# A change to a kernel

A Trainium2 kernel in Tile. Each change is traced through the code before it is run; then its result is given, and at the end why.

## The inputs

From the reference program:

~~~python
D_MODEL = 1024
BATCH = 1
SEQ = 256
DEPTH = 2
GRID_W = 64
CTX_LEN = 256
EPS = 1e-6
CHUNK = 64
F32 = jnp.float32
NA_HEAD_DIM = 64
NA_WIDTH = D_MODEL // 2
NA_HEADS = NA_WIDTH // NA_HEAD_DIM
WIN_ROWS = 8
WIN_COLS = 16
COL_BLOCK = 16
HG_WIDTH = D_MODEL // 2
HG_HEAD_DIM = 128
HG_HEADS = HG_WIDTH // HG_HEAD_DIM
EVEN_IN = 3 * NA_WIDTH + 5 * HG_WIDTH
EVEN_MIX = NA_WIDTH + HG_WIDTH
SSD_INNER = 2 * D_MODEL
SSD_HEAD_DIM = 64
SSD_HEADS = SSD_INNER // SSD_HEAD_DIM
SSD_GROUPS = 4
SSD_STATE = 128
SSD_CONV = 3
SSD_XBC = SSD_INNER + 2 * SSD_GROUPS * SSD_STATE
SSD_IN = SSD_INNER + SSD_XBC + 2 * SSD_HEADS
D_FF = ((8 * D_MODEL // 3 + 127) // 128) * 128
FFN_CONV = 3
N_EVEN = (DEPTH + 1) // 2
N_ODD = DEPTH // 2
kernel_name = 'hybrid_natten_hgrn2_ssd_prefix_dit'
~~~

The reference program's inputs, by name, type and shape:

~~~text
x: float32 [1, 256, 1024]
c: float32 [1, 1024]
ctx: float32 [1, 256, 1024]
c_ctx: float32 [1024]
w_mod: float32 [2, 1024, 6144]
b_mod: float32 [2, 6144]
norm_mix: float32 [2, 1024]
norm_ffn: float32 [2, 1024]
ffn_w_up: float32 [2, 1024, 5632]
ffn_conv_w: float32 [2, 3, 2816]
ffn_conv_b: float32 [2, 2816]
ffn_w_down: float32 [2, 2816, 1024]
hy_w_in: float32 [1, 1024, 4096]
hy_w_out: float32 [1, 1024, 1024]
na_q_gain: float32 [1, 64]
na_k_gain: float32 [1, 64]
na_rpb: float32 [1, 8, 15, 31]
hg_out_gain: float32 [1, 128]
hg_lb_fwd: float32 [3, 512]
hg_lb_bwd: float32 [3, 512]
ssd_w_in: float32 [1, 1024, 5184]
ssd_conv_w: float32 [1, 3, 3072]
ssd_conv_b: float32 [1, 3072]
ssd_dt_bias_fwd: float32 [1, 32]
ssd_dt_bias_bwd: float32 [1, 32]
ssd_a_log_fwd: float32 [1, 32]
ssd_a_log_bwd: float32 [1, 32]
ssd_d: float32 [1, 32]
ssd_norm_gain: float32 [1, 2048]
ssd_w_out: float32 [1, 2048, 1024]
~~~

## The kernel

This version passes the check below. Parts that the changes do not touch are left out, as marked.

~~~python
from contextlib import ExitStack, nullcontext
import numpy as np
import concourse.bass as bass
import concourse.tile as tile
from concourse import mybir
F32 = mybir.dt.float32
F32R = mybir.dt.float32r
I32 = mybir.dt.int32
U8 = mybir.dt.uint8
AF = mybir.ActivationFunctionType
ALU = mybir.AluOpType
AX = mybir.AxisListType
P = 128
T = 512
S = 256
NK = 8
D_FF = 2816
NFF = D_FF // P
FF_CHUNKS = ((0, 8), (8, 7), (15, 7))
EPS = 1e-6
NEG = -1e30
STREAMS = (0, 1)
BATCH = 4
def cust(ap, off, dims):
    return bass.AP(tensor=ap.tensor, offset=ap.offset + off,
                   ap=[list(ap.ap[0])] + [list(d) for d in dims])
def mod_cols(g, kt):
    if g == 0:
        return kt, 8 + kt
    if g == 2:
        return 24 + kt, 32 + kt
    i = (16 if kt < 4 else 40) + 2 * (kt % 4)
    return i, i + 1
class Net:
    def __init__(self, tc, ctx, ins, out):
        self.tc, self.nc, self.ctx, self.i, self.out = tc, tc.nc, ctx, ins, out
        nc = self.nc
        pool = lambda name, bufs, **kw: ctx.enter_context(tc.tile_pool(name=name, bufs=bufs, **kw))
# ... lines 39 to 46 left out
        def load(name, shape, dt=F32, eng=None):
            t = c.tile(shape, dt, name=f"c_{name}")
            (eng or nc.scalar).dma_start(t, ins[name])
            return t
        self.cc = load("cc", [P, NK, 2], eng=nc.sync)
        self.ident = load("ident", [P, P])
        self.gains = load("gains", [P, 4, NK])
        self.bmod = load("bmod", [P, 2, 48])
        self.h = self.main.tile([P, NK, T], F32, name="h")
        self.ones = c.tile([P, P], F32, name="ones")
        nc.vector.memset(self.ones, 1.0)
        self.eps = c.tile([P, 1], F32, name="eps")
        nc.vector.memset(self.eps, EPS)
        self.c15 = c.tile([P, 1], F32, name="c15")
        nc.vector.memset(self.c15, 1.5)
        self.modT = c.tile([P, 2, 48, 2], F32, name="modT")
        self.A = c.tile([P, 2, 2, NK, 2], F32, name="A")
        self.pending, self.loaded, self.open = [], [], None
        s = c.tile([P, NK, 38], F32, name="silu_c")
# ... lines 66 to 69 left out
    def load_params(self):
        self.small = self.load("small", [P, 32])
        self.fconv = self.load("fconv", [P, 2, NFF, 4])
        self.sconv = self.load("sconv", [P, 24, 4])
    def act_set(self, n, after):
        with self.tc.issue_after(after.ins):
            self.nc.scalar.add_instruction(mybir.InstLoadActFuncSet(
                name=self.nc.get_next_instruction_name(), act_func_set_id=n, engine=mybir.EngineType.Activation,
                ins=[], outs=[]))
    def nm(self, s):
        self.n += 1
        return f"{s}_{self.n}"
    def ps_a(self):
        return self.psA.tile([P, T], F32, tag="a", name=self.nm("a"))
    def ps_s(self):
        return self.psS.tile([P, T], F32, tag="s", name=self.nm("s"))
    def ps_b(self, tag="b"):
        if self.ps0:
            return self.ps0.tile([P, T], F32, tag=tag, bufs=2 if tag == "b" else 1, name=self.nm(tag))
        return self.psB.tile([P, T], F32, tag="b", name=self.nm("b"))
    def open_psum(self, start):
        if start:
            self.es0 = ExitStack()
            self.ps0 = self.es0.enter_context(self.tc.tile_pool(name="ps0", bufs=1, space=bass.MemoryType.PSUM))
        else:
            self.es0.close()
            self.ps0 = None
            self.psB = self.ctx.enter_context(self.tc.tile_pool(name="psB", bufs=3, space=bass.MemoryType.PSUM))
    def wsplit(self, src, shape):
        nc = self.nc
        n = shape[1] * shape[2]
        raw = self.w.tile([P, 1024], F32, tag="raw", bufs=4, name=self.nm("raw"))[:, :n]
        nc.sync.dma_start(raw.rearrange("p (a b) -> p a b", a=shape[1]), src)
        hi = self.w.tile([P, 1024], F32R, tag="whi", bufs=4, name=self.nm("whi"))[:, :n]
        lo = self.w.tile([P, 1024], F32R, tag="wlo", bufs=4, name=self.nm("wlo"))[:, :n]
        nc.scalar.copy(hi, raw)
        nc.vector.tensor_tensor(out=lo, in0=raw, in1=hi.bitcast(F32), op=ALU.subtract)
        v = lambda t: t.rearrange("p (a b) -> p a b", a=shape[1])
        return v(hi), v(lo)
    def mm3(self, ps, whi, wlo, xhi, xlo, first, last):
        mm = self.nc.tensor.matmul
        mm(ps, whi, xlo, start=first, stop=False)
        mm(ps, whi, xhi, start=False, stop=False)
        mm(ps, wlo, xhi, start=False, stop=last)
    def proj(self, ps, src, xhi, xlo, k0=0, nk=NK, first=True, last=True, toks=slice(0, T)):
        whi, wlo = self.wsplit(src, [P, nk, P])
        for k in range(nk):
            self.mm3(ps, whi[:, k, :], wlo[:, k, :], xhi[:, k0 + k, toks], xlo[:, k0 + k, toks],
                     first and k == 0, last and k == nk - 1)
    def proj_tm(self, pss, srcs, xhi, xlo, tiles, width):
        kb = 1024 // width
        for b, src in enumerate(srcs):
            whi, wlo = self.wsplit(src, [P, kb, width])
            for kk in range(kb):
                k = b * kb + kk
                for ps, tt in zip(pss, tiles):
                    tok = slice(tt * P, (tt + 1) * P)
                    mm = self.nc.tensor.matmul
                    mm(ps, xhi[:, k, tok], wlo[:, kk, :], start=(k == 0), stop=False)
                    mm(ps, xhi[:, k, tok], whi[:, kk, :], start=False, stop=False)
                    mm(ps, xlo[:, k, tok], whi[:, kk, :], start=False, stop=(k == NK - 1))
    def mod_load(self, l, g, k0, n, m, pool=None, bufs=3):
        w = (pool or self.w).tile([P, NK, 2 * P], F32, tag="wm", bufs=bufs, name=self.nm("wm"))
        self.nc.sync.dma_start(w, self.i["wmod"][l, g, k0 + m])
        return w, l, g, k0, n, m
    def mod_block(self, w, l, g, k0, n, m):
        nc = self.nc
        if m == 0:
            self.mps = self.ps_b("m")
        ps = self.mps
        for k in range(NK):
            j = k % 4
            nc.tensor.matmul(ps[32 * j:32 * j + 32, :2 * P], self.silu_c[:, k, 6 - 2 * m:38 - 2 * m], w[:, k, :],
                             start=(m == 0 and k < 4), stop=(m == n - 1 and k >= 4))
        if m < n - 1:
            return None
        rows = self.w.tile([P, 2 * P], F32, tag="mrow", bufs=1, name=self.nm("mrow"))
        nc.vector.tensor_copy(rows, ps[:, :2 * P])
        return ps, rows, l, g, k0, n
    def mod_finish(self, ps, rows, l, g, k0, n):
# ... lines 150 to 154 left out
        res = self.w.tile([P, 2, 8], F32, tag="mres", bufs=2, name=self.nm("mres"))[:, :, :2 * n]
        nc.vector.tensor_reduce(out=res, in_=cust(ps, 2 * P, [[P, 2], [1, 2 * n], [32, 4]]), axis=AX.X, op=ALU.add)
        dst = cust(self.modT[:, l, i0, :], 0, [[2 * dc, 2], [2 * dm, n], [1, 2]])
        bias = cust(self.bmod[:, l, i0:i0 + 1], 0, [[dc, 2], [dm, n], [0, 2]])
# ... lines 159 to 164 left out
    def queue(self, l, groups, size):
        self.pending += [(l, g, k0, size, m) for g in groups for k0 in range(0, NK, size) for m in range(size)]
        self.fetch()
    def fetch(self):
        while self.pending and len(self.loaded) < 3:
            self.loaded.append(self.mod_load(*self.pending.pop(0)))
    def flush(self):
        if self.open:
            self.mod_finish(*self.open)
            self.open = None
    def bg(self, n=1, after=None):
        for _ in range(n):
            self.flush()
            if self.loaded:
                with self.tc.issue_after(after.ins) if after else nullcontext():
                    self.open = self.mod_block(*self.loaded.pop(0))
                self.fetch()
    def mod_now(self, *a):
        self.mod_finish(*self.mod_block(*self.mod_load(*a)))
    def mod(self, l, chunk, k, s):
        return self.modT[:, l, chunk * 8 + k, s:s + 1]
    def rsqrt(self, out, ps, n):
        self.nc.scalar.activation(out, ps, AF.Ln, bias=self.eps, scale=1.0 / n)
        self.nc.scalar.activation(out, out, AF.Exp, scale=-0.5)
    def rsqrt_few(self, y, x, n, pool):
        nc = self.nc
        c = y.shape[-1]
        v, t = (pool.tile([P, 4], F32, tag=g, bufs=1, name=self.nm(g))[:, :c] for g in ("rsv", "rst"))
        nc.vector.tensor_scalar(out=v, in0=x, scalar1=1.0 / n, scalar2=EPS, op0=ALU.mult, op1=ALU.add)
        yi = y.bitcast(I32)
        nc.vector.tensor_scalar(out=yi, in0=v.bitcast(I32), scalar1=1, scalar2=None, op0=ALU.logical_shift_right)
        nc.vector.tensor_scalar(out=yi, in0=yi, scalar1=-1.0, scalar2=float(0x5F3759DF), op0=ALU.mult, op1=ALU.add)
        for _ in range(3):
            nc.vector.tensor_tensor(out=t, in0=y, in1=y, op=ALU.mult)
            nc.vector.scalar_tensor_tensor(out=t, in0=t, scalar=-0.5, in1=v, op0=ALU.mult, op1=ALU.mult)
            nc.vector.scalar_tensor_tensor(out=y, in0=t, scalar=1.5, in1=y, op0=ALU.add, op1=ALU.mult)
    def sumsq(self, k, tok):
        nc = self.nc
        n = tok.stop - tok.start
        if k == 0:
            self.acc = self.w.tile([P, T], F32, tag="nacc", bufs=1, name=self.nm("nacc"))[:, :n]
            nc.scalar.activation(self.acc, self.h[:, k, tok], AF.Square)
            return
        sq = self.w.tile([P, T], F32, tag="nsq", bufs=1, name=self.nm("nsq"))[:, :n]
        nc.scalar.activation(sq, self.h[:, k, tok], AF.Square)
        nc.vector.tensor_tensor(out=self.acc, in0=self.acc, in1=sq, op=ALU.add)
    def norm_r(self, n, meanwhile=None):
        nc = self.nc
        nt = n // P
        ps = self.ps_b()
        for b in range(nt):
            last = nc.tensor.matmul(ps[:, b:b + 1], self.acc[:, b * P:(b + 1) * P], self.ones[:, 0:1], start=True, stop=True)
        if meanwhile:
            meanwhile(last)
        r = self.w.tile([P, 4], F32, tag="nr", bufs=1, name=self.nm("nr"))[:, :nt]
        self.rsqrt_few(r, ps[:, :nt], 1024, self.w)
        pr = self.ps_b()[:, :n]
        for b in range(nt):
            nc.tensor.matmul(pr[:, b * P:(b + 1) * P], r[:, b:b + 1].to_broadcast([P, P]), self.ident, start=True, stop=True)
        return pr
    def first_norm(self, p):
        nc = self.nc
        ps = self.ps_b()
        tile_ = lambda tag, bufs: p.tile([P, T], F32, tag=tag, bufs=bufs, name=self.nm(tag))
        acc = None
        for k in range(NK):
            if k % 2 == 0:
                nc.sync.dma_start(self.h[:, k:k + 2], self.i["xT"][:, k:k + 2])
            sq = tile_("fsq", 4)
            if k == NK - 1:
                nc.vector.tensor_tensor(out=sq, in0=self.h[:, k], in1=self.h[:, k], op=ALU.mult)
            else:
                last = nc.scalar.activation(sq, self.h[:, k], AF.Square)
            if 3 <= k < 6:
                nc.vector.tensor_tensor(out=sq, in0=sq, in1=acc, op=ALU.add)
            acc = sq
            if not 2 <= k < 5:
                nc.tensor.matmul(ps, self.ones, sq, start=(k == 0), stop=(k == NK - 1))
        self.act_set(6, last)
        r, t = tile_("fr", 1), tile_("ft", 1)
        self.rsqrt(r, ps, 1024)
        nc.scalar.activation(t, r, AF.Square)
        nc.vector.scalar_tensor_tensor(out=t, in0=ps, scalar=1024 * EPS, in1=t, op0=ALU.add, op1=ALU.mult)
        nc.scalar.activation(t, t, AF.Identity, scale=-0.5 / 1024, bias=self.c15)
        nc.vector.tensor_tensor(out=r, in0=r, in1=t, op=ALU.mult)
        return r
    def norm_u(self, l, which, k, r, xhi, xlo, streams, pool, balance=True):
        nc = self.nc
        lo_t = streams[0] * S
        toks = slice(lo_t, (streams[-1] + 1) * S)
        n = toks.stop - toks.start
        t = pool.tile([P, T], F32, tag="nt", bufs=2, name=self.nm("nt"))[:, :n]
        if balance:
            nc.vector.tensor_tensor(out=t, in0=self.h[:, k, toks], in1=r, op=ALU.mult)
        for s in streams:
            tok, rel = slice(s * S, (s + 1) * S), slice(s * S - lo_t, s * S - lo_t + S)
            a, sh = self.A[:, l, which, k, s:s + 1], self.mod(l, (0, 3)[which], k, s)
            if balance:
                nc.scalar.activation(t[:, rel], t[:, rel], AF.Identity, bias=sh, scale=a)
                continue
            nc.vector.scalar_tensor_tensor(out=t[:, rel], in0=self.h[:, k, tok], scalar=a, in1=r[:, rel],
                                           op0=ALU.mult, op1=ALU.mult)
            u = nc.scalar.activation(xhi[:, k, tok], t[:, rel], AF.Identity, bias=sh)
            nc.vector.scalar_tensor_tensor(out=xlo[:, k, tok], in0=t[:, rel], scalar=sh, in1=xhi[:, k, tok].bitcast(F32),
                                           op0=ALU.add, op1=ALU.subtract)
        return self.split_to(xhi[:, k, toks], xlo[:, k, toks], t) if balance else u
    def norm_mod(self, l, which, xhi, xlo, streams, pool):
        self.bg(2)
        r = self.norm_r(S * len(streams), lambda i: self.bg(2, i))
        for k in range(NK):
            self.norm_u(l, which, k, r, xhi, xlo, streams, pool, False)
    def residual(self, l, chunk, n, ps, streams, final=False):
        for s in streams:
            off = s * S if len(streams) == 2 else 0
            self.nc.vector.scalar_tensor_tensor(
                out=self.h[:, n, s * S:(s + 1) * S], in0=ps[:, off:off + S], scalar=self.mod(l, chunk, n, s),
                in1=self.h[:, n, s * S:(s + 1) * S], op0=ALU.mult, op1=ALU.add)
        if final:
            self.sumsq(n, slice(streams[0] * S, (streams[-1] + 1) * S))
    def split_to(self, hi, lo, src):
        c = self.nc.scalar.copy(hi, src)
        self.nc.vector.tensor_tensor(out=lo, in0=src, in1=hi.bitcast(F32), op=ALU.subtract)
        return c
    def conv3(self, out, ps, cw, nseq):
        nc = self.nc
        nc.scalar.activation(out, ps, AF.Identity, bias=cw[:, 3:4], scale=cw[:, 1:2])
        o = out.rearrange("p (s t) -> p s t", s=nseq)
        a = ps.rearrange("p (s t) -> p s t", s=nseq)
        nc.vector.scalar_tensor_tensor(out=o[:, :, 1:], in0=a[:, :, :S - 1], scalar=cw[:, 0:1], in1=o[:, :, 1:],
                                       op0=ALU.mult, op1=ALU.add)
        nc.vector.scalar_tensor_tensor(out=o[:, :, :S - 1], in0=a[:, :, 1:], scalar=cw[:, 2:3],
                                       in1=o[:, :, :S - 1], op0=ALU.mult, op1=ALU.add)
    def ffn(self, l, streams, xhi, xlo, last):
        nc, tc = self.nc, self.tc
        n = S * len(streams)
        toks = slice(streams[0] * S, (streams[-1] + 1) * S)
        with tc.tile_pool(name=f"ffn{l}", bufs=1) as p:
            self.norm_mod(l, 1, xhi, xlo, streams, p)
            for c, (f0, nf) in enumerate(FF_CHUNKS):
                hh = p.tile([P, NK, n], F32R, tag="hh", name=self.nm("hh"))
                hl = p.tile([P, NK, n], F32R, tag="hl", name=self.nm("hl"))
                for j in range(nf):
                    f = f0 + j
                    pa, pv = self.ps_a()[:, :n], self.ps_s()[:, :n]
                    self.proj(pa, self.i["wup"][l, f], xhi, xlo, toks=toks)
                    self.proj(pv, self.i["wup"][l, NFF + f], xhi, xlo, toks=toks)
                    if not last and f % 2 == 1 and f < 8:
                        self.bg()
                    if f == (1 if last else 9):
                        self.flush()
                    t = p.tile([P, n], F32, tag="t", bufs=2, name=self.nm("t"))
                    self.conv3(t, pa, self.fconv[:, l, f, :], len(streams))
                    nc.scalar.activation(t, t, AF.Gelu_apprx_tanh)
                    nc.vector.tensor_tensor(out=t, in0=t, in1=pv, op=ALU.mult)
                    self.split_to(hh[:, j, :], hl[:, j, :], t)
                for m in range(NK):
                    ps = self.ps_a()[:, :n]
                    self.proj(ps, self.i["wdn"][l, m, :, f0:f0 + nf], hh, hl, nk=nf, toks=slice(0, n))
                    self.residual(l, 5, m, ps, streams, not last and c == len(FF_CHUNKS) - 1)
                    if last and c == len(FF_CHUNKS) - 1:
                        nc.scalar.dma_start(self.out[:, m, :], self.h[:, m, S:T])
    def hgrn_consts(self, p):
        nc = self.nc
        x = p.tile([P, 2, 3, 4], F32, name="lbx")
        nc.scalar.dma_start(x, self.i["hg_lb"])
        m = p.tile([P, 2, 4], F32, name="lbm")
        nc.vector.tensor_tensor(out=m, in0=x[:, :, 0], in1=x[:, :, 1], op=ALU.max)
        nc.vector.tensor_tensor(out=m, in0=m, in1=x[:, :, 2], op=ALU.max)
        nc.vector.tensor_tensor(out=x, in0=x, in1=m.unsqueeze(2).to_broadcast([P, 2, 3, 4]), op=ALU.subtract)
        nc.scalar.activation(x, x, AF.Exp)
        o = p.tile([P, 2, 4], F32, name="lbo")
        lb = p.tile([P, 2, 4], F32, name="lb")
        nc.vector.tensor_tensor(out=o, in0=x[:, :, 1], in1=x[:, :, 2], op=ALU.add)
        nc.vector.tensor_tensor(out=m, in0=o, in1=x[:, :, 0], op=ALU.add)
        nc.vector.reciprocal(m, m)
        nc.vector.tensor_tensor(out=lb, in0=x[:, :, 0], in1=m, op=ALU.mult)
        nc.vector.tensor_tensor(out=o, in0=o, in1=m, op=ALU.mult)
        return lb, o
    def hgrn_pair(self, pr, xhi, xlo, p, lb, om, first=None):
        nc = self.nc
        win = self.i["win0"]
        W2 = 2 * T
        q, gate = self.h[:, 2 * pr:2 * pr + 2], self.h[:, 4 + 2 * pr:6 + 2 * pr]
        Q = p.tile([P, 2, 2, T], F32, tag="Q", bufs=2, name=self.nm("Q"))
        K = p.tile([P, 2, 2, T], F32, tag="K", bufs=2, name=self.nm("K"))
        f = p.tile([P, 2, 2, T], F32, tag="f", bufs=1, name=self.nm("f"))
        v = p.tile([P, 4, 2, P], F32, tag="v", bufs=2, name=self.nm("v"))
# ... lines 352 to 375 left out
        pv = [(self.ps_a() if b < 3 else self.ps_s())[:, 0:256] for b in range(4)]
        self.proj_tm(pv, [self.i["wi0"][pr, b] for b in range(2)], xhi, xlo, range(4), 256)
        self.bg(2)
        for tt in range(4):
            nc.scalar.copy(v[:, tt].rearrange("p a b -> p (a b)"), pv[tt])
        att = p.tile([P, 2, 2, 2, S], F32, tag="att", bufs=1, name=self.nm("att"))
        attc = p.tile([P, 8, 32], F32, tag="attc", bufs=1, name=self.nm("attc"))
# ... lines 383 to 392 left out
        for m in (0, 1, 2, 4, 8, 16, 32, 64):
            lev = m.bit_length()
            if m < 32:
                kc = p.tile([P, 2, T], F32, tag="kc", bufs=2, name=self.nm("kc"))
# ... lines 397 to 446 left out
        for hh in range(2):
# ... lines 448 to 454 left out
        for hh in range(2):
# ... lines 456 to 461 left out
        kT = p.tile([P, 2, 2, 2, P], F32, tag="kT", bufs=1, name=self.nm("kT"))
        Sx = p.tile([P, 2, 2, P], F32, tag="Sx", bufs=1, name=self.nm("Sx"))
# ... lines 464 to 476 left out
        for hh in range(2):
            ps = self.ps_b()
            for st in STREAMS:
# ... lines 480 to 483 left out
                if st == 1:
                    for d in (0, 1):
                        nc.tensor.matmul(o, Sx[:, d, hh], Q[:, 1 - d, hh, S:T], start=False, stop=(d == 1))
            y = self.h[:, 4 + 2 * pr + hh]
            sq = p.tile([P, T], F32, tag="sq", bufs=2, name=self.nm("sq"))
            last = nc.scalar.activation(sq, ps, AF.Square)
            if hh == 0:
                self.act_set(6, last)
# ... lines 492 to 497 left out
    def attention(self, xhi, xlo, mhi, mlo, p):
        nc = self.nc
        win = self.i["win0"]
        va = p.tile([P, 4, T], F32, name="va")
        pv = [self.ps_a() if b < 3 else self.ps_s() for b in range(4)]
        self.proj_tm(pv, [self.i["wv0"][b] for b in range(4)], xhi, xlo, range(4), 512)
        self.bg(3)
        for tt in range(4):
            last = nc.scalar.copy(va[:, tt], pv[tt])
        self.act_set(6, last)
        def heads(i):
            qs = p.tile([P, 2, T], F32R, tag="qs", bufs=2, name=self.nm("qs"))
            ks = p.tile([P, 2, T], F32R, tag="ks", bufs=2, name=self.nm("ks"))
            kl = p.tile([P, T], F32R, tag="kl", bufs=2, name=self.nm("kl"))
            for dst, base, col in ((qs, 0, 0), (ks, 4, 1)):
# ... lines 513 to 515 left out
                sq = p.tile([P, T], F32, tag="sq", bufs=2, name=self.nm("sq"))
# ... lines 517 to 520 left out
                t = p.tile([P, T], F32, tag="rt", bufs=2, name=self.nm("rt"))
# ... lines 522 to 536 left out
        def mix(i, qs, ks, kl):
            for st in (0, 1):
# ... lines 539 to 541 left out
                for e in range(2):
                    hd, rows = 2 * i + e, slice(64 * e, 64 * e + 64)
                    pT = p.tile([P, 4, S], F32, tag="pT", bufs=3, name=self.nm("pT"))
                    pTs.append(pT)
                    for qt in range(2):
# ... lines 547 to 550 left out
                        if st == 1:
                            bias = p.tile([P, S], F32, tag="bias", bufs=3, name=self.nm("bias"))
                            nc.sync.dma_start(bias, self.i["bias"][hd, qt])
                            nc.vector.tensor_tensor(out=ps[:, S:], in0=ps[:, S:], in1=bias, op=ALU.add)
                        sm = p.tile([P, 4], F32, tag="sm", bufs=4, name=self.nm("sm"))
                        nc.vector.tensor_reduce(out=sm[:, 0:1], in_=ps, axis=AX.X, op=ALU.max, negate=True)
                        pr = p.tile([P, T], F32, tag="pr", bufs=3, name=self.nm("pr"))[:, :w]
# ... lines 558 to 576 left out
    def hybrid(self, xhi, xlo):
        nc, tc = self.nc, self.tc
        with ExitStack() as es:
            p0 = es.enter_context(tc.tile_pool(name="hy0", bufs=1))
            self.open_psum(True)
            first = [self.ps_a() if n < 3 else self.ps_s() for n in range(5)]
            with tc.tile_pool(name="nm0", bufs=1) as p:
# ... lines 584 to 588 left out
                for k in range(NK):
# ... lines 590 to 593 left out
                    u = self.norm_u(0, 0, k, r, xhi, xlo, STREAMS, p, False)
                    last = u if k == 2 else last
                    for n in range(7):
                        self.mm3(first[n], whi[:, n], wlo[:, n], xhi[:, k], xlo[:, k], k == 0, k == NK - 1)
            with tc.issue_after(last.ins):
                self.load_params()
                self.masks = p0.tile([P, 5, 32], U8, name="masks")
                self.id32 = p0.tile([P, 32], F32, name="id32")
                nc.scalar.dma_start(self.id32, self.i["id32"])
                self.blk2 = p0.tile([P, P], F32, name="blk2")
                nc.scalar.dma_start(self.blk2, self.i["blk2"])
                with tc.tile_pool(name="mkw", bufs=1) as p:
                    mf = p.tile([P, 5, 32], F32, name="mf")
# ... lines 607 to 609 left out
            self.qkg = p0.tile([P, 2], F32, name="qkg")
# ... lines 611 to 613 left out
            with tc.tile_pool(name="hg", bufs=1) as p:
                for pr in range(2):
                    self.hgrn_pair(pr, xhi, xlo, p, lb, om, first if pr == 0 else None)
            p = es.enter_context(tc.tile_pool(name="na", bufs=1))
            mhi = p.tile([P, 4, T], F32R, name="mhi")
            mlo = p.tile([P, 4, T], F32R, name="mlo")
# ... lines 620 to 626 left out
            for n in range(NK):
                ps = self.ps_a()
                whi, wlo = self.wsplit(self.i["wo0"][n], [P, NK, P])
                for c, k in enumerate((4, 5, 6, 7, 0, 1, 2, 3)):
                    hi, lo = (xhi, xlo) if k >= 4 else (mhi, mlo)
                    self.mm3(ps, whi[:, k], wlo[:, k], hi[:, k], lo[:, k], c == 0, c == 7)
                self.residual(0, 2, n, ps, STREAMS, True)
    def ssd(self, xhi, xlo):
        nc, tc = self.nc, self.tc
        with ExitStack() as es:
            with tc.tile_pool(name="nm1", bufs=1) as pn:
                self.norm_mod(1, 0, xhi, xlo, STREAMS, pn)
            keep = es.enter_context(tc.tile_pool(name="dec", bufs=1))
            p = es.enter_context(tc.tile_pool(name="ssd", bufs=1))
            dec, sums = self.ssd_decays(xhi, xlo, keep, p)
            yhi = p.tile([P, 16, S], F32R, name="yhi")
            ylo = p.tile([P, 16, S], F32R, name="ylo")
            for g in range(4):
                self.ssd_group(g, xhi, xlo, p, dec, yhi, ylo, sums if g == 0 else None)
                self.bg(1)
            self.flush()
            acc = {}
            for n, b in [(n, b) for b in (0, 1) for n in range(5)] + [(n, b) for n in range(5, NK) for b in (0, 1)]:
                if b == 0:
                    acc[n] = (self.ps_s() if n in (3, 4) else self.ps_a())[:, :S]
                self.proj(acc[n], self.i["wo1"][n, b], yhi, ylo, k0=8 * b, first=(b == 0), last=(b == 1),
                          toks=slice(0, S))
                if b == 1:
                    self.residual(1, 2, n, acc[n], (1,), True)
    def ssd_decays(self, xhi, xlo, keep_pool, p):
        nc = self.nc
        d = {}
        keep = lambda name, shape, dt=F32: keep_pool.tile(shape, dt, name=name)
        d["cbc"] = nc.dram_tensor("cum_scratch", [2, 2, 32, P], F32, kind="Internal").ap()
# ... lines 661 to 669 left out
        t1, t2 = (p.tile([P, 8, P], F32, tag=g, bufs=1, name=self.nm(g)) for g in ("bcF", "bcB"))
        t3 = p.tile([P, 2, 8, 64], F32, tag="ys", bufs=1, name=self.nm("ys"))
        t4 = p.tile([P, 8, 64], F32, tag="wx", bufs=2, name=self.nm("wx"))
# ... lines 673 to 675 left out
        MID_F, MID_B, LE, GE, GT, LT = range(6)
        ps = self.ps_a()
        self.proj(ps, self.i["wdt"], xhi, xlo)
        self.bg(2)
        bias, alog = self.small[:, 3:4], self.small[:, 4:5]
        ab, e, l, t = (t3[:, i // 2, 4 * (i % 2):4 * (i % 2) + 4].rearrange("p a b -> p (a b)") for i in range(4))
        rl, ll = (t4[:, 4 * i:4 * i + 4].rearrange("p a b -> p (a b)") for i in range(2))
        for st in STREAMS:
# ... lines 684 to 686 left out
        nc.scalar.activation(e, ab, AF.Exp, scale=-1.0)
        av = keep("av", [P, 1])
        nc.scalar.activation(av, alog, AF.Exp)
        nc.scalar.activation(l, e, AF.Ln, bias=1.0)
        ts = nc.vector.tensor_scalar
        tt = nc.vector.tensor_tensor
        ts(out=t, in0=e, scalar1=-0.25, scalar2=1.0 / 3, op0=ALU.mult, op1=ALU.add)
        tt(out=t, in0=t, in1=e, op=ALU.mult)
# ... lines 695 to 699 left out
        tt(out=l, in0=l, in1=rl, op=ALU.add)
        ts(out=ll, in0=l, scalar1=av, scalar2=-1.0, op0=ALU.mult, op1=ALU.mult)
        def sums():
            pt = self.ps_b()
            for i, src in enumerate((l, ll)):
# ... lines 705 to 749 left out
            for dr in (0, 1):
                tt(out=d["wc"][:, dr], in0=d["wc"][:, dr], in1=tok[:, 0, :, 0, dr], op=ALU.mult)
            nc.vector.tensor_copy(d["dtB"], tok[:, 0, :, 1, 1])
        return d, sums
    def ssd_group(self, g, xhi, xlo, p, d, yhi, ylo, before=None):
        nc = self.nc
        win = self.i["win1"]
        mm = nc.tensor.matmul
        tt = nc.vector.tensor_tensor
        tl = lambda shape, tag, bufs=1: p.tile(shape, F32, tag=tag, bufs=bufs, name=self.nm(tag))
        hs = slice(g * 8, g * 8 + 8)
        xt = tl([P, 4, 4, P], "xt")
        Bt = tl([P, 4, P], "Bt")
        BT = tl([P, T], "BT")
        CT = tl([P, S], "CT")
        for i in range(6):
            idx = (16 + g, 20 + g, *(4 * g + c for c in range(4)))[i]
            n, toks = (S, slice(S, T)) if i == 1 else (T, slice(0, T))
            ps = self.ps_a()[:, :n]
            self.proj(ps, win[idx], xhi, xlo, toks=toks)
            dst = (BT, CT)[i] if i < 2 else tl([P, T], "xf", 2)
            self.conv3(dst, ps, self.sconv[:, idx, :], n // S)
            nc.scalar.activation(dst, dst, AF.Silu)
# ... lines 773 to 778 left out
        if before:
            before()
            self.bg(2)
        pz = [self.ps_s() for _ in range(2)]
        self.proj_tm(pz, [self.i["wz1"][g, b] for b in range(4)], xhi, xlo, (2, 3), 512)
        z = [self.h[:, 2 * b:2 * b + 2, 0:S] for b in (0, 1)]
        for b in (0, 1):
            nc.scalar.activation(z[b], pz[b].rearrange("p (a c) -> p a c", a=2), AF.Silu)
        bc_p = lambda a: a.unsqueeze(2).to_broadcast([P, 8, 64])
        xv = lambda b: xt[:, b].rearrange("p i c -> p (i c)").rearrange("p (h e) -> p h e", h=8)
        Sc, Sn = tl([P, 2, 8, 64], "Sc"), tl([P, 2, 8, 64], "Sn")
        for dr in (0, 1):
# ... lines 791 to 806 left out
        nc.vector.tensor_copy(cb.rearrange("p a b -> p (a b)"), pcb[:, :S])
        sm = tl([P, 4], "sm", 2)
        ys = tl([P, 2, 8, 64], "ys")
        for b in (0, 1):
# ... lines 811 to 823 left out
            tt(out=bcF, in0=bcF, in1=cb[:, b].unsqueeze(1).to_broadcast([P, 8, P]), op=ALU.mult)
            st = ((Sc, Sn), (Sn, Sc))[b]
            y, y2 = ys[:, b], tl([P, 8, 64], "wx", 2)
            v3 = lambda a: a.rearrange("p (h e) -> p h e", h=8)
            tt(out=y, in0=xv(2 + b), in1=bc_p(coef), op=ALU.mult)
            for dr in (0, 1):
                pq = self.ps_b()
                mm(pq, CT[:, b * P:(b + 1) * P], st[dr][:, dr].rearrange("p h e -> p (h e)"), start=True, stop=True)
                tt(out=y2, in0=v3(pq), in1=bc_p(d["expc"][:, dr, b, hs]), op=ALU.mult)
# ... lines 833 to 836 left out
            tt(out=y, in0=y, in1=v3(py), op=ALU.add)
            yf = y.rearrange("p h e -> p (h e)")
            y2d = yf.rearrange("p (a c) -> p a c", a=2)
# ... lines 840 to 843 left out
        for b in (0, 1):
            yf = ys[:, b].rearrange("p h e -> p (h e)")
            nc.vector.tensor_scalar(out=yf, in0=yf, scalar1=rr[:, b:b + 1], scalar2=None, op0=ALU.mult)
            pt = self.ps_b()
            for c in range(4):
                nc.tensor.transpose(pt[:, c * P:(c + 1) * P], yf[:, c * P:(c + 1) * P], self.ident)
# ... lines 850 to 856 left out
    def run(self):
        xhi = self.main.tile([P, NK, T], F32R, name="xhi")
        xlo = self.main.tile([P, NK, T], F32R, name="xlo")
        self.hybrid(xhi, xlo)
        self.ffn(0, STREAMS, xhi, xlo, False)
        self.ssd(xhi, xlo)
        self.ffn(1, (1,), xhi, xlo, True)
# ... lines 864 to 878 left out
def _bias_index():
    q = np.arange(S)
    r, c = q // 64, q % 64
    dr = r[None, :] - r[:, None] + 7
    dc = c[None, :] - c[:, None] + 15
    start = np.clip(c - 8, 0, 48)[:, None]
    inside = (c[None, :] >= start) & (c[None, :] < start + 16)
    return np.where(inside, dr * 31 + np.clip(dc, 0, 30), 15 * 31)
# ... lines 887 to 928 left out
def kernel(**inputs):
# ... lines 930 to 934 left out
    ins = {k: nc.dram_tensor(f"in_{k}", v.shape, mybir.dt.from_np(v.dtype), kind="ExternalInput").ap()
           for k, v in arrays.items()}
    out = nc.dram_tensor("out_h", (P, NK, S), F32, kind="ExternalOutput").ap()
# ... lines 938 to 943 left out
~~~

## The check

Each version is built for the chip and then run in the instruction-level simulator with its race detector on. The run must end, and the outputs must be finite and agree with the reference within bounds. A version can fail by a data race, a semaphore race, a deadlock, NaN or inf, wrong values, a read of memory that it has not written, or a refusal by the build. The simulator fills memory that was never written with NaN and refuses most reads of bytes that still belong to an earlier tile. Tile gives a tile its slot at its first write; tiles of one tag take their slots in the order in which the code first writes them, while other ready work may be reordered; a deadlock over slots is found when the kernel is built.

## Change 1, to the kernel above

~~~diff
--- before.py
+++ after.py
@@ -200,27 +200,27 @@
             nc.vector.scalar_tensor_tensor(out=y, in0=t, scalar=1.5, in1=y, op0=ALU.add, op1=ALU.mult)
     def sumsq(self, k, tok):
         nc = self.nc
-        n = tok.stop - tok.start
         if k == 0:
-            self.acc = self.w.tile([P, T], F32, tag="nacc", bufs=1, name=self.nm("nacc"))[:, :n]
-            nc.scalar.activation(self.acc, self.h[:, k, tok], AF.Square)
+            self.acc = self.w.tile([P, T], F32, tag="nacc", bufs=1, name=self.nm("nacc"))
+            nc.scalar.activation(self.acc[:, tok], self.h[:, k, tok], AF.Square)
             return
-        sq = self.w.tile([P, T], F32, tag="nsq", bufs=1, name=self.nm("nsq"))[:, :n]
+        sq = self.w.tile([P, T], F32, tag="nsq", bufs=2, name=self.nm("nsq"))[:, tok]
         nc.scalar.activation(sq, self.h[:, k, tok], AF.Square)
-        nc.vector.tensor_tensor(out=self.acc, in0=self.acc, in1=sq, op=ALU.add)
-    def norm_r(self, n, meanwhile=None):
-        nc = self.nc
-        nt = n // P
+        nc.vector.tensor_tensor(out=self.acc[:, tok], in0=self.acc[:, tok], in1=sq, op=ALU.add)
+    def norm_r(self, st, meanwhile=None):
+        nc = self.nc
         ps = self.ps_b()
-        for b in range(nt):
-            last = nc.tensor.matmul(ps[:, b:b + 1], self.acc[:, b * P:(b + 1) * P], self.ones[:, 0:1], start=True, stop=True)
+        for b in range(2):
+            t0 = st * S + b * P
+            last = nc.tensor.matmul(ps[:, b:b + 1], self.acc[:, t0:t0 + P], self.ones[:, 0:1], start=True, stop=True)
         if meanwhile:
             meanwhile(last)
-        r = self.w.tile([P, 4], F32, tag="nr", bufs=1, name=self.nm("nr"))[:, :nt]
-        self.rsqrt_few(r, ps[:, :nt], 1024, self.w)
-        pr = self.ps_b()[:, :n]
-        for b in range(nt):
-            nc.tensor.matmul(pr[:, b * P:(b + 1) * P], r[:, b:b + 1].to_broadcast([P, P]), self.ident, start=True, stop=True)
+        r = self.w.tile([P, 4], F32, tag="nr", bufs=2, name=self.nm("nr"))[:, :2]
+        self.rsqrt_few(r, ps[:, :2], 1024, self.w)
+        pr = self.ps_b()
+        for b in range(2):
+            nc.tensor.matmul(pr[:, st * S + b * P:st * S + (b + 1) * P], r[:, b:b + 1].to_broadcast([P, P]), self.ident,
+                             start=True, stop=True)
         return pr
     def first_norm(self, p):
         nc = self.nc
@@ -248,39 +248,56 @@
         nc.scalar.activation(t, t, AF.Identity, scale=-0.5 / 1024, bias=self.c15)
         nc.vector.tensor_tensor(out=r, in0=r, in1=t, op=ALU.mult)
         return r
-    def norm_u(self, l, which, k, r, xhi, xlo, streams, pool, balance=True):
-        nc = self.nc
-        lo_t = streams[0] * S
-        toks = slice(lo_t, (streams[-1] + 1) * S)
-        n = toks.stop - toks.start
-        t = pool.tile([P, T], F32, tag="nt", bufs=2, name=self.nm("nt"))[:, :n]
-        if balance:
-            nc.vector.tensor_tensor(out=t, in0=self.h[:, k, toks], in1=r, op=ALU.mult)
+    def norm_u(self, l, which, k, r, xhi, xlo, streams=STREAMS):
+        nc = self.nc
+        t = self.w.tile([P, T], F32, tag="nsq", bufs=2, name=self.nm("nt"))
         for s in streams:
-            tok, rel = slice(s * S, (s + 1) * S), slice(s * S - lo_t, s * S - lo_t + S)
+            tok = slice(s * S, (s + 1) * S)
             a, sh = self.A[:, l, which, k, s:s + 1], self.mod(l, (0, 3)[which], k, s)
-            if balance:
-                nc.scalar.activation(t[:, rel], t[:, rel], AF.Identity, bias=sh, scale=a)
-                continue
-            nc.vector.scalar_tensor_tensor(out=t[:, rel], in0=self.h[:, k, tok], scalar=a, in1=r[:, rel],
+            nc.vector.scalar_tensor_tensor(out=t[:, tok], in0=self.h[:, k, tok], scalar=a, in1=r[:, tok],
                                            op0=ALU.mult, op1=ALU.mult)
-            u = nc.scalar.activation(xhi[:, k, tok], t[:, rel], AF.Identity, bias=sh)
-            nc.vector.scalar_tensor_tensor(out=xlo[:, k, tok], in0=t[:, rel], scalar=sh, in1=xhi[:, k, tok].bitcast(F32),
+            u = nc.scalar.activation(xhi[:, k, tok], t[:, tok], AF.Identity, bias=sh)
+            nc.vector.scalar_tensor_tensor(out=xlo[:, k, tok], in0=t[:, tok], scalar=sh, in1=xhi[:, k, tok].bitcast(F32),
                                            op0=ALU.add, op1=ALU.subtract)
-        return self.split_to(xhi[:, k, toks], xlo[:, k, toks], t) if balance else u
-    def norm_mod(self, l, which, xhi, xlo, streams, pool):
-        self.bg(2)
-        r = self.norm_r(S * len(streams), lambda i: self.bg(2, i))
+        return u
+    def norm_mod(self, l, which, xhi, xlo, st, meanwhile=None):
+        r = self.norm_r(st, meanwhile)
         for k in range(NK):
-            self.norm_u(l, which, k, r, xhi, xlo, streams, pool, False)
-    def residual(self, l, chunk, n, ps, streams, final=False):
+            self.norm_u(l, which, k, r, xhi, xlo, (st,))
+    def proj_by_stream(self, pss, srcs, xs, after=None):
+        ws = [self.wsplit(src, [P, src.shape[1], P]) for src in srcs]
+        for s in STREAMS:
+            tok = slice(s * S, (s + 1) * S)
+            for ps, (whi, wlo) in zip(pss, ws):
+                order = [(k, *xs(k)) for k in range(whi.shape[1])]
+                order.sort(key=lambda o: -o[3])
+                for c, (k, hi, lo, _) in enumerate(order):
+                    self.mm3(ps[:, tok], whi[:, k], wlo[:, k], hi[:, tok], lo[:, tok], c == 0, c == len(order) - 1)
+            if after:
+                after(s)
+    def residual(self, l, chunk, n, ps, streams):
         for s in streams:
             off = s * S if len(streams) == 2 else 0
             self.nc.vector.scalar_tensor_tensor(
                 out=self.h[:, n, s * S:(s + 1) * S], in0=ps[:, off:off + S], scalar=self.mod(l, chunk, n, s),
                 in1=self.h[:, n, s * S:(s + 1) * S], op0=ALU.mult, op1=ALU.add)
-        if final:
-            self.sumsq(n, slice(streams[0] * S, (streams[-1] + 1) * S))
+    def out_tiles(self, l, chunk, srcs, xs, which, xhi, xlo):
+        for n in range(NK - 3):
+            ps = self.ps_a()
+            whi, wlo = self.wsplit(srcs[n], [P, srcs[n].shape[1], P])
+            order = [(k, *xs(k)) for k in range(whi.shape[1])]
+            order.sort(key=lambda o: -o[3])
+            for c, (k, hi, lo, _) in enumerate(order):
+                self.mm3(ps, whi[:, k], wlo[:, k], hi, lo, c == 0, c == len(order) - 1)
+            self.residual(l, chunk, n, ps, STREAMS)
+            self.sumsq(n, slice(0, T))
+        pss = [self.ps_a() for _ in range(3)]
+        def after(s):
+            for n, ps in zip(range(NK - 3, NK), pss):
+                self.residual(l, chunk, n, ps[:, s * S:(s + 1) * S], (s,))
+                self.sumsq(n, slice(s * S, (s + 1) * S))
+            self.norm_mod(*which, xhi, xlo, s)
+        self.proj_by_stream(pss, srcs[NK - 3:], xs, after)
     def split_to(self, hi, lo, src):
         c = self.nc.scalar.copy(hi, src)
         self.nc.vector.tensor_tensor(out=lo, in0=src, in1=hi.bitcast(F32), op=ALU.subtract)
@@ -298,29 +315,40 @@
         nc, tc = self.nc, self.tc
         n = S * len(streams)
         toks = slice(streams[0] * S, (streams[-1] + 1) * S)
+        up = lambda f, v: self.i["wup"][l, v * NFF + f]
         with tc.tile_pool(name=f"ffn{l}", bufs=1) as p:
-            self.norm_mod(l, 1, xhi, xlo, streams, p)
+            made = {}
+            if not last:
+                for f, v in ((0, 0), (0, 1), (1, 0)):
+                    made[f, v] = self.ps_s() if v else self.ps_a()
+                self.proj_by_stream(list(made.values()), [up(*i) for i in made], lambda k: (xhi[:, k], xlo[:, k], 0))
             for c, (f0, nf) in enumerate(FF_CHUNKS):
                 hh = p.tile([P, NK, n], F32R, tag="hh", name=self.nm("hh"))
                 hl = p.tile([P, NK, n], F32R, tag="hl", name=self.nm("hl"))
                 for j in range(nf):
                     f = f0 + j
-                    pa, pv = self.ps_a()[:, :n], self.ps_s()[:, :n]
-                    self.proj(pa, self.i["wup"][l, f], xhi, xlo, toks=toks)
-                    self.proj(pv, self.i["wup"][l, NFF + f], xhi, xlo, toks=toks)
-                    if not last and f % 2 == 1 and f < 8:
+                    for v in (0, 1):
+                        if (f, v) not in made:
+                            made[f, v] = (self.ps_s() if v else self.ps_a())[:, :n]
+                            self.proj(made[f, v], up(f, v), xhi, xlo, toks=toks)
+                    pa, pv = made[f, 0], made[f, 1]
+                    if not last and f % 2 == 1:
                         self.bg()
-                    if f == (1 if last else 9):
+                    if f == (1 if last else 17):
                         self.flush()
                     t = p.tile([P, n], F32, tag="t", bufs=2, name=self.nm("t"))
                     self.conv3(t, pa, self.fconv[:, l, f, :], len(streams))
                     nc.scalar.activation(t, t, AF.Gelu_apprx_tanh)
                     nc.vector.tensor_tensor(out=t, in0=t, in1=pv, op=ALU.mult)
                     self.split_to(hh[:, j, :], hl[:, j, :], t)
+                down = [self.i["wdn"][l, m, :, f0:f0 + nf] for m in range(NK)]
+                if not last and c == len(FF_CHUNKS) - 1:
+                    self.out_tiles(l, 5, down, lambda k: (hh[:, k], hl[:, k], 0), (1, 0), xhi, xlo)
+                    continue
                 for m in range(NK):
                     ps = self.ps_a()[:, :n]
-                    self.proj(ps, self.i["wdn"][l, m, :, f0:f0 + nf], hh, hl, nk=nf, toks=slice(0, n))
-                    self.residual(l, 5, m, ps, streams, not last and c == len(FF_CHUNKS) - 1)
+                    self.proj(ps, down[m], hh, hl, nk=nf, toks=slice(0, n))
+                    self.residual(l, 5, m, ps, streams)
                     if last and c == len(FF_CHUNKS) - 1:
                         nc.scalar.dma_start(self.out[:, m, :], self.h[:, m, S:T])
     def hgrn_consts(self, p):
@@ -485,7 +513,7 @@
                     for d in (0, 1):
                         nc.tensor.matmul(o, Sx[:, d, hh], Q[:, 1 - d, hh, S:T], start=False, stop=(d == 1))
             y = self.h[:, 4 + 2 * pr + hh]
-            sq = p.tile([P, T], F32, tag="sq", bufs=2, name=self.nm("sq"))
+            sq = self.w.tile([P, T], F32, tag="nsq", bufs=2, name=self.nm("sq"))
             last = nc.scalar.activation(sq, ps, AF.Square)
             if hh == 0:
                 self.act_set(6, last)
@@ -591,7 +619,7 @@
                     for a in mods[:2] if k == 0 else mods[k + 1:k + 2]:
                         self.open = self.mod_block(*self.mod_load(*a, p, 5))
                         self.flush()
-                    u = self.norm_u(0, 0, k, r, xhi, xlo, STREAMS, p, False)
+                    u = self.norm_u(0, 0, k, r, xhi, xlo)
                     last = u if k == 2 else last
                     for n in range(7):
                         self.mm3(first[n], whi[:, n], wlo[:, n], xhi[:, k], xlo[:, k], k == 0, k == NK - 1)
@@ -624,25 +652,19 @@
             self.bg(16)
             self.flush()
             self.queue(1, (0, 2, 1), BATCH)
-            for n in range(NK):
-                ps = self.ps_a()
-                whi, wlo = self.wsplit(self.i["wo0"][n], [P, NK, P])
-                for c, k in enumerate((4, 5, 6, 7, 0, 1, 2, 3)):
-                    hi, lo = (xhi, xlo) if k >= 4 else (mhi, mlo)
-                    self.mm3(ps, whi[:, k], wlo[:, k], hi[:, k], lo[:, k], c == 0, c == 7)
-                self.residual(0, 2, n, ps, STREAMS, True)
+            xs = lambda k: (xhi[:, k], xlo[:, k], 1) if k >= 4 else (mhi[:, k], mlo[:, k], 0)
+            self.out_tiles(0, 2, [self.i["wo0"][n] for n in range(NK)], xs, (0, 1), xhi, xlo)
     def ssd(self, xhi, xlo):
         nc, tc = self.nc, self.tc
         with ExitStack() as es:
-            with tc.tile_pool(name="nm1", bufs=1) as pn:
-                self.norm_mod(1, 0, xhi, xlo, STREAMS, pn)
             keep = es.enter_context(tc.tile_pool(name="dec", bufs=1))
             p = es.enter_context(tc.tile_pool(name="ssd", bufs=1))
-            dec, sums = self.ssd_decays(xhi, xlo, keep, p)
+            dec, sums, made = self.ssd_decays(xhi, xlo, keep, p)
             yhi = p.tile([P, 16, S], F32R, name="yhi")
             ylo = p.tile([P, 16, S], F32R, name="ylo")
             for g in range(4):
-                self.ssd_group(g, xhi, xlo, p, dec, yhi, ylo, sums if g == 0 else None)
+                self.ssd_group(g, xhi, xlo, p, dec, yhi, ylo, made, sums if g == 0 else None)
+                made = {}
                 self.bg(1)
             self.flush()
             acc = {}
@@ -652,7 +674,10 @@
                 self.proj(acc[n], self.i["wo1"][n, b], yhi, ylo, k0=8 * b, first=(b == 0), last=(b == 1),
                           toks=slice(0, S))
                 if b == 1:
-                    self.residual(1, 2, n, acc[n], (1,), True)
+                    self.residual(1, 2, n, acc[n], (1,))
+                    self.sumsq(n, slice(S, T))
+            self.bg(2)
+            self.norm_mod(1, 1, xhi, xlo, 1, lambda i: self.bg(2, i))
     def ssd_decays(self, xhi, xlo, keep_pool, p):
         nc = self.nc
         d = {}
@@ -668,17 +693,17 @@
         nc.scalar.dma_start(d["dskip"], self.i["ssd_d"].to_broadcast([P, 32]))
         d["maskL"] = keep("maskL", [P, P], U8)
         t1, t2 = (p.tile([P, 8, P], F32, tag=g, bufs=1, name=self.nm(g)) for g in ("bcF", "bcB"))
-        t3 = p.tile([P, 2, 8, 64], F32, tag="ys", bufs=1, name=self.nm("ys"))
         t4 = p.tile([P, 8, 64], F32, tag="wx", bufs=2, name=self.nm("wx"))
         tri = t2[:, 0:6]
         nc.scalar.dma_start(tri, self.i["tri"])
         nc.vector.tensor_copy(d["maskL"], tri[:, 4, :].bitcast(F32))
         MID_F, MID_B, LE, GE, GT, LT = range(6)
-        ps = self.ps_a()
-        self.proj(ps, self.i["wdt"], xhi, xlo)
+        pss = [self.ps_a() for _ in range(3)]
+        self.proj_by_stream(pss, [self.i["wdt"], self.i["win1"][16], self.i["win1"][0]], lambda k: (xhi[:, k], xlo[:, k], 0))
+        ps = pss[0]
         self.bg(2)
         bias, alog = self.small[:, 3:4], self.small[:, 4:5]
-        ab, e, l, t = (t3[:, i // 2, 4 * (i % 2):4 * (i % 2) + 4].rearrange("p a b -> p (a b)") for i in range(4))
+        ab, e, l, t = (self.h[:, 4 + i, 0:S] for i in range(4))
         rl, ll = (t4[:, 4 * i:4 * i + 4].rearrange("p a b -> p (a b)") for i in range(2))
         for st in STREAMS:
             r, x = slice(64 * st, 64 * st + 64), ps[64 * st:64 * st + 64, st * S:(st + 1) * S]
@@ -750,8 +775,8 @@
             for dr in (0, 1):
                 tt(out=d["wc"][:, dr], in0=d["wc"][:, dr], in1=tok[:, 0, :, 0, dr], op=ALU.mult)
             nc.vector.tensor_copy(d["dtB"], tok[:, 0, :, 1, 1])
-        return d, sums
-    def ssd_group(self, g, xhi, xlo, p, d, yhi, ylo, before=None):
+        return d, sums, {0: pss[1], 2: pss[2]}
+    def ssd_group(self, g, xhi, xlo, p, d, yhi, ylo, made, before=None):
         nc = self.nc
         win = self.i["win1"]
         mm = nc.tensor.matmul
@@ -765,8 +790,10 @@
         for i in range(6):
             idx = (16 + g, 20 + g, *(4 * g + c for c in range(4)))[i]
             n, toks = (S, slice(S, T)) if i == 1 else (T, slice(0, T))
-            ps = self.ps_a()[:, :n]
-            self.proj(ps, win[idx], xhi, xlo, toks=toks)
+            ps = made.get(i)
+            if ps is None:
+                ps = self.ps_a()[:, :n]
+                self.proj(ps, win[idx], xhi, xlo, toks=toks)
             dst = (BT, CT)[i] if i < 2 else tl([P, T], "xf", 2)
             self.conv3(dst, ps, self.sconv[:, idx, :], n // S)
             nc.scalar.activation(dst, dst, AF.Silu)
@@ -778,7 +805,7 @@
             nc.scalar.copy(Bt if i == 0 else xt[:, :, i - 2, :], pt.rearrange("p (b c) -> p b c", b=4))
         if before:
             before()
-            self.bg(2)
+            self.bg(3)
         pz = [self.ps_s() for _ in range(2)]
         self.proj_tm(pz, [self.i["wz1"][g, b] for b in range(4)], xhi, xlo, (2, 3), 512)
         z = [self.h[:, 2 * b:2 * b + 2, 0:S] for b in (0, 1)]
@@ -806,7 +833,6 @@
             mm(pcb[:, b * P:(b + 1) * P], BT[:, S + b * P:S + (b + 1) * P], CT[:, b * P:(b + 1) * P], start=True, stop=True)
         nc.vector.tensor_copy(cb.rearrange("p a b -> p (a b)"), pcb[:, :S])
         sm = tl([P, 4], "sm", 2)
-        ys = tl([P, 2, 8, 64], "ys")
         for b in (0, 1):
             dg = tl([P, P], "dg")
             nc.vector.scalar_tensor_tensor(out=dg, in0=cb[:, b], scalar=1.0, in1=self.ident, op0=ALU.mult,
@@ -823,30 +849,31 @@
             nc.scalar.activation(bcF, bcF, AF.Exp)
             tt(out=bcF, in0=bcF, in1=cb[:, b].unsqueeze(1).to_broadcast([P, 8, P]), op=ALU.mult)
             st = ((Sc, Sn), (Sn, Sc))[b]
-            y, y2 = ys[:, b], tl([P, 8, 64], "wx", 2)
-            v3 = lambda a: a.rearrange("p (h e) -> p h e", h=8)
-            tt(out=y, in0=xv(2 + b), in1=bc_p(coef), op=ALU.mult)
+            y2d = self.h[:, 4 + 2 * b:6 + 2 * b, 0:S]
+            y = y2d.rearrange("p a (h e) -> p a h e", h=4)
+            y2 = tl([P, 2, 4, 64], "wx", 2)
+            v4 = lambda a: a.rearrange("p (a h e) -> p a h e", a=2, h=4)
+            bc4 = lambda a: a.rearrange("p (a h) -> p a h", a=2).unsqueeze(3).to_broadcast([P, 2, 4, 64])
+            tt(out=y, in0=v4(xt[:, 2 + b].rearrange("p i c -> p (i c)")), in1=bc4(coef), op=ALU.mult)
             for dr in (0, 1):
                 pq = self.ps_b()
                 mm(pq, CT[:, b * P:(b + 1) * P], st[dr][:, dr].rearrange("p h e -> p (h e)"), start=True, stop=True)
-                tt(out=y2, in0=v3(pq), in1=bc_p(d["expc"][:, dr, b, hs]), op=ALU.mult)
+                tt(out=y2, in0=v4(pq), in1=bc4(d["expc"][:, dr, b, hs]), op=ALU.mult)
                 tt(out=y, in0=y, in1=y2, op=ALU.add)
             py = self.ps_b()
             for h in range(8):
                 mm(py[:, h * 64:(h + 1) * 64], bcF[:, h], xv(2 + b)[:, h], start=True, stop=True)
-            tt(out=y, in0=y, in1=v3(py), op=ALU.add)
-            yf = y.rearrange("p h e -> p (h e)")
-            y2d = yf.rearrange("p (a c) -> p a c", a=2)
+            tt(out=y, in0=y, in1=v4(py), op=ALU.add)
             tt(out=y2d, in0=y2d, in1=z[b], op=ALU.mult)
             nc.scalar.activation(z[b], y2d, AF.Square, accum_out=sm[:, 1 + b:2 + b])
         rr = tl([P, 2], "rr", 2)
         self.rsqrt_few(rr, sm[:, 1:3], 512, p)
         for b in (0, 1):
-            yf = ys[:, b].rearrange("p h e -> p (h e)")
+            yf = self.h[:, 4 + 2 * b:6 + 2 * b, 0:S]
             nc.vector.tensor_scalar(out=yf, in0=yf, scalar1=rr[:, b:b + 1], scalar2=None, op0=ALU.mult)
             pt = self.ps_b()
             for c in range(4):
-                nc.tensor.transpose(pt[:, c * P:(c + 1) * P], yf[:, c * P:(c + 1) * P], self.ident)
+                nc.tensor.transpose(pt[:, c * P:(c + 1) * P], yf[:, c // 2, c % 2 * P:c % 2 * P + P], self.ident)
             for c in range(4):
                 k = 4 * g + c
                 ng = self.small[:, 8 + k:9 + k]
~~~

### Trace

1. Hunks in order.
 - `sumsq`: `acc` becomes a full [P,T] tile indexed by `tok`; `nsq` gets bufs=2.
 - `norm_r`: one stream per call; `nr` bufs=2; `pr` is a full bank, half written.
 - `norm_u`: `t` moves to the `w` pool under `nsq`; absolute columns; the `balance` path goes.
 - `norm_mod`: one stream, optional `meanwhile`, no leading `bg(2)`.
 - New `proj_by_stream` and `out_tiles`; `residual` loses `final`.
 - `ffn`: three projections made early in `made`; `bg` on every odd f; flush at 17; last down chunk through `out_tiles`.
 - `hgrn_pair`: `sq` moves to `w`/`nsq`.
 - `hybrid`: uses `out_tiles` with norm (0,1).
 - `ssd`: norm (1,0) removed, norm (1,1) added at the end.
 - `ssd_decays`: three banks by stream; scratch in `self.h[:, 4+i, 0:S]` instead of tag `ys`.
 - `ssd_group`: takes `made`; `bg(3)`; y lives in `h[:, 4:8, 0:S]`.

2. `sumsq`. In `out_tiles`, n=0 creates `acc` and squares columns 0..511; n=1..4 add. Then n=5,6,7 add on 0..255, and later on 256..511. In `ssd` the pair list gives (0..4, b=0), then (0..4, b=1), so n=0 finishes first and creates `acc`; only 256..511 is written. Is 0..255 read there? `t0 = st * S + b * P` with st=1 gives 256 and 384. Only written bytes are read.

3. `norm_r` and `norm_u`. st=0 writes `pr` 0..255, st=1 writes 256..511; `r[:, tok]` reads exactly that half. `r` is [:, :2], both columns written. `first_norm` returns a [P,T] tile, so the default `STREAMS` call reads columns that exist.

4. `proj_by_stream`, has_written bits. For each bank, stream 0 runs start..stop on columns 0..255, then stream 1's start clears the bank's bits. Could that break stream 0's sum? Each group is complete before stream 1 starts in TensorE program order, and a start clears bits, not data. Could ready work put stream 1 first? Stream 0's inputs are produced first: `norm_mod` for s=0 comes before s=1. With `after`, stream 1's writes also follow the residual's reads.

5. Bank conflict: `residual(..., ps[:, s*S:(s+1)*S], (s,))` lets VectorE read columns 0..255 while TensorE next writes 256..511 of the same bank. The Trainium skill (PSUM) says disjoint columns of one bank and quadrant still collide. Both accesses are to one tile, however, and Tile serializes two engines on one bank within a tensor. Stream 1's first matmul waits for the read: lost overlap, but ordered.

6. xhi/xlo overwritten during `out_tiles`. In `hybrid`, k>=4 reads xhi. Tiles n=0..4 read all 512 columns first. For the last three, s=0 matmuls read 0..255, then norm writes xhi[:, 0..7, 0:256]; s=1 matmuls read 256..511, disjoint. Only after them does norm s=1 write 256..511. The sort puts k=4..7 first, then 0..3, as before; `mhi[:, k]` is reached only for k<4. In `ffn` the down products read hh/hl and all up products came earlier, so xhi is free.

7. Modulation blocks. `queue(1, (0,2,1), 4)` gives 24. Old count: 4+4+4+2+2+4+4=24. New: odd f from 1 to 21 is 11, decays 2 (13), `bg(3)` (16), four groups (20), end of ssd 2+2 (24).
 - Norm (1,0) needs blocks 1..8: the 8th opens at f=15 and is finished by the flush in f=17's `bg`.
 - Norm (1,1) needs 9..16: finished by the flush in group 0's trailing `bg(1)`.
 - Residual chunk 2 needs 17..20: flushed after the groups.
 - Chunk 5 needs 21..24: flushed at f==1 in the last ffn.
 For layer 0, `bg(16)` and a flush precede `out_tiles`; two groups hold exactly 16 blocks. What was queued there is left out.

8. PSUM slots. The passing code's three `first` in `ps_a` and two in `ps_s`, with psB bufs=3, imply 3+2+3 banks; the pool lines themselves are left out. After f=21 blocks 9..11 keep an "m" tile in tag `b`. Then norm s=0 takes ps and pr; norm s=1's ps needs the first ps released by `rsqrt_few`, and its pr is first written after its own ps is released by `rsqrt_few`. Neither depends on anything later, so no cycle. At the end of ssd: m, ps, pr make 3.
 Tag `a`: decays take three. `made` holds pss[1] and pss[2]; i=1 needs pss[0]'s slot, freed by reads in decays already issued. i=2 consumes pss[2], i=3 takes pss[1]'s slot, freed at i=0. `ffn` takes two `a` and one `s`, then (1,1) takes the other `s`. Nothing waits forward.

9. Weight slots: three `whi`/`wlo` live out of four, with no `wsplit` inside `after`. The following three wait only for earlier matmuls. Tag `nsq`: sumsq, norm_u and hgrn all ask for 2, and each tile dies within a few instructions.

10. SBUF. `w` grows 2080 bytes; nm0, ffn and nm1 lose `nt` (4096), `ys` loses 4096, hg loses `sq` if no hidden line uses it. The attention pool `na` gains nothing to offset this. Sum: main 49152; w 49152+24576+1024+128+2048+4096+128=81152; constants about 5120; hy0 about 1050; na 24576+8192+8192+4096+4096+4096+12288+3072+128+6144=74880. Total about 211354 against about 208 KiB. It fits by about 1.5 KB on the printed tiles. Hidden lines of attention could add to it, and no printed line does.

11. `h` as scratch in ssd. Who still needs h[:, 4:8, 0:S]? Norm (1,0) for stream 0 read it earlier; layer 1 residuals and the output use S:T. ab, e, l, t are [P,256] in rows 4..7. `sums` reads l before any y write in group 0; z uses rows 0..3. Whether a hidden line of `sums` still names `t3` cannot be seen.

12. y shapes. `y2d` is [P,2,256], b=0 rows 4,5 and b=1 rows 6,7; y is [P,2,4,64]. `v4` splits 512 as 2*4*64; `bc4` turns [P,8] into [P,2,4,64] with step 0. Three free dims are already used by `hgrn_consts` in a tensor_tensor, and the skill's access pattern is 4-D. Column c*128 of 512 equals row c//2, offset (c%2)*128, so the transposes match. PSUM appears only as one input per instruction.

13. `made` in ssd: index 0 is win1[16]=16+g, index 2 is win1[0], both n=512; `made = {}` after g=0. In ffn keys (0,0),(0,1),(1,0) match the value order. `src.shape[1]` is 7 for the last down chunk (`f0:f0 + nf`), 8 elsewhere if `_layout`, left out, keeps [P,8,P], which the `wsplit` DMA shape needs.

14. Weighing: no fault was found. The riskiest access is TensorE writing the second half of a bank that VectorE reads, closed by same-tile bank serialization; next is SBUF space in `na`, closed only by the printed sum. The forecast is that the version passes.

Verdict before the run: it passes the check (chance of passing: 79 in 100).

### Result

The version passed the check.

## Why change 1 passed

A near version read memory that it had not written, or went out of bounds:

~~~text
RuntimeError: Attempt to read data for sbuf tensor modT_85 (id: 14) accessed memory that's uninitialized
~~~

From that version to this one:

~~~diff
--- before.py
+++ after.py
@@ -806,5 +806,5 @@
         if before:
             before()
-            self.bg(2)
+            self.bg(3)
         pz = [self.ps_s() for _ in range(2)]
         self.proj_tm(pz, [self.i["wz1"][g, b] for b in range(4)], xhi, xlo, (2, 3), 512)
~~~

The tightest place is the count of background modulation blocks. `queue(1, (0, 2, 1), BATCH)` makes 3·2·4 = 24. By `mod_cols`, blocks 17..20 (group 1, k0=0) fill columns 16..23, which is chunk 2, and `mod_block` returns something to finish only at `m == n - 1`, so block 20 must be opened and then flushed.

Before `residual(1, 2, n, acc[n], (1,))` the old kernel ran 4 (ffn norm) + 4 (f = 1, 3, 5, 7) + 4 (ssd norm) + 2 + 2 + 4 = 20. The change replaces the first 12 by 11 (odd f up to 21). `self.bg(3)` restores the lost one: 11 + 2 + 3 + 4 = 20, and `self.flush()` after the groups finishes it.

The near version has `self.bg(2)`: 19 blocks, `self.open` is None, the flush does nothing, and block 20 comes only in the `bg(2)` after the residuals. The message names `modT` uninitialized; the first such read is likely the scalar `self.mod(1, 2, n, 1)`, since the message names no instruction. The deciding rule, that `modT` must be written earlier in the code than it is read, comes from the code and the message: Tile orders accesses but cannot supply a missing writer.

On a chip. No chip run of this version is shown, and a pass in the simulator leaves that open.

The trace in hindsight. The forecast was right. Step 7 decided it: recounted, 11, 13, 16, 20 and 24 all hold, as do the old 24 and each flush. It did not say that the margin at chunk 2 is zero, and step 14 named other accesses as riskiest. Step 4 is false in "Stream 0's inputs are produced first": in `out_tiles`, `hh`, `hl`, `mhi` and `mlo` hold both streams before either group starts; there the order on one PSUM tile rests on the residual's VectorE read, which Tile orders against the matmuls of both streams, and elsewhere on TensorE queue order alone. Step 10's 211354 adds up, about 1.5 KB under about 208 KiB. The pass settles its doubt about space in `na`, step 11's about `sums` and step 13's about `_layout`, all of which rested on left-out lines, as did step 7's layer 0 queue and step 8's pool sizes.

To carry over. When a change moves or removes calls that advance a background queue, recount the items issued and flushed before each consumer, mapping each item to the columns it writes; here the margin before `residual(1, 2, ...)` is zero.
